# A change to a kernel

A Trainium2 kernel in Tile. Each change is traced through the code before it is run; then its result is given, and at the end why.

## The inputs

From the reference program:

~~~python
D_MODEL = 1024
BATCH = 1
SEQ = 2048
DEPTH = 2
GRID_W = 64
CTX_LEN = 256
N_EVEN = (DEPTH + 1) // 2
N_ODD = DEPTH // 2
NORM_EPS = 1e-6
SSD_WIDTH = D_MODEL
SSD_HEAD_DIM = 64
SSD_HEADS = SSD_WIDTH // SSD_HEAD_DIM
SSD_GROUPS = 4
SSD_STATE = 128
SSD_CONV = 5
SSD_CHUNK = 128
CONV_CH = SSD_WIDTH + 2 * SSD_GROUPS * SSD_STATE
S5_WIDTH = D_MODEL // 2
S5_GROUP = 16
S5_GROUPS = S5_WIDTH // S5_GROUP
S5_STATE = 64
DT_MIN = 1e-3
DT_MAX = 1e-1
EVEN_CUTS = [SSD_WIDTH, SSD_WIDTH + CONV_CH, SSD_WIDTH + CONV_CH + 2 * SSD_HEADS,
             SSD_WIDTH + CONV_CH + 2 * SSD_HEADS + S5_WIDTH]
EVEN_IN = EVEN_CUTS[-1] + S5_WIDTH
EVEN_OUT = SSD_WIDTH + S5_WIDTH
ATTN_HEAD_DIM = 64
ATTN_Q_HEADS = D_MODEL // ATTN_HEAD_DIM
ATTN_KV_HEADS = 4
ATTN_Q_BLOCK = 128
Q_W = ATTN_Q_HEADS * ATTN_HEAD_DIM
KV_W = ATTN_KV_HEADS * ATTN_HEAD_DIM
ODD_CUTS = [Q_W, Q_W + KV_W, Q_W + 2 * KV_W]
ODD_IN = 2 * Q_W + 2 * KV_W
ROPE_PAIRS = ATTN_HEAD_DIM // 4
ROPE_THETA = 10000.0
~~~

The reference program's inputs, by name, type and shape:

~~~text
x: float32 [1, 2048, 1024]
c: float32 [1, 1024]
ctx: float32 [1, 256, 1024]
c_ctx: float32 [1024]
ada_w: float32 [2, 1024, 3072]
ada_b: float32 [2, 3072]
ev_w_in: float32 [1, 1024, 4128]
ev_conv_w: float32 [1, 2048, 5]
ev_conv_b: float32 [1, 2048]
ev_dt_bias: float32 [1, 2, 16]
ev_a_log: float32 [1, 2, 16]
ev_d_ssd: float32 [1, 16]
ev_ssd_norm: float32 [1, 1024]
ev_lam_re: float32 [1, 2, 32, 64]
ev_lam_im: float32 [1, 2, 32, 64]
ev_log_step: float32 [1, 2, 32]
ev_b_re: float32 [1, 32, 64, 16]
ev_b_im: float32 [1, 32, 64, 16]
ev_c_re: float32 [1, 2, 32, 16, 64]
ev_c_im: float32 [1, 2, 32, 16, 64]
ev_d_s5: float32 [1, 512]
ev_glu_w: float32 [1, 512, 512]
ev_glu_b: float32 [1, 512]
ev_w_out: float32 [1, 1536, 1024]
od_w_in: float32 [1, 1024, 2560]
od_q_gain: float32 [1, 64]
od_k_gain: float32 [1, 64]
od_w_out: float32 [1, 1024, 1024]
final_gain: float32 [1024]
~~~

## The kernel

This version passes the check below. Parts that the changes do not touch are left out, as marked.

~~~python
import math
from contextlib import ExitStack
import concourse.bass as bass
import concourse.tile as tile
from concourse import mybir
from concourse._compat import with_exitstack
from concourse.masks import make_identity
F32 = mybir.dt.float32
F32R = mybir.dt.float32r
F16 = mybir.dt.float16
BF16 = mybir.dt.bfloat16
AF = mybir.ActivationFunctionType
# ... lines 13 to 16 left out
P = 128
DM = 1024
KC = DM // P
T = 2304
NCTX = 256
EPS = 1e-6
TB = [(0, 256), (256, 512), (768, 512), (1280, 512), (1792, 512)]
class Env:
    def __init__(self, ctx, tc, I, S):
        self.ctx, self.tc, self.nc, self.I, self.S = ctx, tc, tc.nc, I, S
def sub_lo(eng, lo, full, hi):
    eng.tensor_tensor(out=lo, in0=full, in1=hi.bitcast(F32), op=ALU.subtract)
def mm3(nc, ps, ah, al, bh, bl, n, first=True, last=True):
    for k in range(n):
        nc.tensor.matmul(ps, ah(k), bh(k), start=first and k == 0, stop=False)
        nc.tensor.matmul(ps, ah(k), bl(k), start=False, stop=False)
        nc.tensor.matmul(ps, al(k), bh(k), start=False, stop=last and k == n - 1)
# ... lines 34 to 46 left out
def modulation(E, parts, width, pool, wps, bufs=2, psbufs=1, ahead=None, bank=None):
    nc, I, S = E.nc, E.I, E.S
    jobs = [dict(layer=l, c=c, col=col) for l, c0, c1, col in parts for c in range(c0, c1, width)]
    n = width // P
    def fetch(j):
# ... lines 52 to 54 left out
        for ks in (slice(0, KC // 2), slice(KC // 2, KC)):
            nc.sync.dma_start(out=J["w"][:, ks], in_=I["ada_w"][J["layer"], b][:, ks, o:o + width])
# ... lines 57 to 59 left out
        J["ps"] = bank() if bank else wps.tile([P, 512], F32, tag="mod", name="modps", bufs=psbufs)
        for k in range(KC):
            nc.tensor.matmul(J["ps"][0:2, :width], E.sc[:, k, :], J["w"][:, k, :], start=(k == 0), stop=False)
        nc.tensor.matmul(J["ps"][0:2, :width], E.ident[0:2, 0:2], J["b"], start=False, stop=True)
    def rows(J):
        J["m"] = pool.tile([2, width], F32, tag="modr", name="modr")
        nc.scalar.activation(out=J["m"], in_=J["ps"][0:2, :width], func=AF.Copy)
# ... lines 67 to 79 left out
    def step(i):
# ... lines 81 to 83 left out
        if i + ahead < len(jobs):
            fetch(i + ahead)
    ahead = ahead or bufs
    for j in range(min(ahead, len(jobs))):
# ... lines 88 to 91 left out
def even_projections(E, last):
    nc, I, S, tc = E.nc, E.I, E.S, E.tc
    v, gp = nc.vector, nc.gpsimd
    NT = T // P
    with ExitStack() as ctx:
        AH, AL = [None] * len(TB), [None] * len(TB)
        for i in reversed(range(len(TB))):
            apool = ctx.enter_context(tc.tile_pool(name=f"ev_a{i}", bufs=1, reuse_waits="tile"))
            AH[i] = apool.tile([P, KC, TB[i][1]], F32R, tag=f"ah{i}", name=f"ah{i}")
            AL[i] = apool.tile([P, KC, TB[i][1]], F32R, tag=f"al{i}", name=f"al{i}")
# ... lines 102 to 112 left out
        def split(blk):
            wh = wpool.tile([P, KC, P], F32R, tag="wh", name="wh", bufs=4)
            wl = wpool.tile([P, KC, P], F32R, tag="wl", name="wl", bufs=4)
            for h, r in enumerate(raw.pop(blk)):
                ks = slice(h * KC // 2, (h + 1) * KC // 2)
                nc.scalar.activation(out=wh[:, ks], in_=r, func=AF.Copy)
                sub_lo(gp, wl[:, ks], r, wh[:, ks])
            return wh, wl
        def unit(w, i):
            n, m = TB[i][1], w[0].shape[2]
            ps = mps.tile([P, 512], F32, tag="mm", name="mmps")
            mm3(nc, ps[:m, :n], lambda k: w[0][:, k], lambda k: w[1][:, k],
                lambda k: AH[i][:, k, :], lambda k: AL[i][:, k, :], KC)
# ... lines 126 to 128 left out
        def run_later(keep=0):
            while len(later) > keep:
                later.pop(0)()
        def to_natural(pool, src, dst, t0, n, c0):
# ... lines 133 to 138 left out
            nc.sync.dma_start(out=dst[t0:t0 + n, c0:c0 + P].rearrange("(t p) c -> p t c", p=P),
                              in_=o[:, :n].rearrange("p (t c) -> p t c", c=P))
        ctx.enter_context(tc.manual_schedule())
        with tc.tile_pool(name="ev_st", bufs=2, reuse_waits="tile") as st:
            X = {}
# ... lines 144 to 152 left out
            def transposed(ti, q):
                i, t = where[ti]
                s = 1 if i == 0 else 0
                tk = slice(t * P, (t + 1) * P)
                x = X[ti]
                ks = slice(4 * q, 4 * q + 4)
                pt = tps.tile([P, 512], F32, tag="tp", name="tp")
                for k in range(4):
                    nc.tensor.transpose(pt[:, k * P:(k + 1) * P], x[:, (4 * q + k) * P:(4 * q + k + 1) * P], E.ident)
                a = st.tile([P, 4, P], F32, tag="a", name="a")
                for k in range(4):
                    kk = 4 * q + k
                    nc.scalar.activation(out=a[:, k], in_=pt[:, k * P:(k + 1) * P], func=AF.Identity,
# ... lines 166 to 172 stand in the diff
            load(2)
            norm(0)
            norm(1)
            W = [split(0)]
            fetch(1)
            ready = 0
            def prepare(n):
                nonlocal ready
                for _ in range(n):
                    if ready < 2 * NT:
                        ti, q = divmod(ready, 2)
                        if q == 0 and 1 < ti + 1 < NT:
                            norm(ti + 1)
                        transposed(ti, q)
                        if q and ti + 3 < NT:
# ... lines 188 to 190 left out
            for i, (t0, n) in enumerate(TB):
                for blk in range(4):
# ... lines 193 to 201 left out
                    nc.scalar.activation(out=o[:, :n], in_=ps[:, :n], func=AF.Copy)
                    nc.sync.dma_start(out=S["uT"][blk * P:(blk + 1) * P, t0:t0 + n], in_=o[:, :n])
                    later.append(lambda o=o, t0=t0, n=n, blk=blk: to_natural(st, o, S["un"], t0, n, blk * P))
# ... lines 205 to 211 left out
        def halo(r, n, prev):
            if prev is None:
# ... lines 214 to 218 left out
        def conv(r, cb, t0, n):
# ... lines 220 to 227 left out
            if cb < 8:
                later.append(lambda: to_natural(cpool, o, S["xn"], t0, n, cb * P))
            elif cb < 12:
                nc.sync.dma_start(out=S["bT"][(cb - 8) * P:(cb - 7) * P, t0:t0 + n], in_=o[:, :n])
                later.append(lambda: to_natural(cpool, o, S["bn"], t0, n, (cb - 8) * P))
            else:
                nc.sync.dma_start(out=S["cT"][(cb - 12) * P:(cb - 11) * P, t0:t0 + n], in_=o[:, :n])
        def time_step_weights():
# ... lines 236 to 238 left out
            nc.scalar.activation(out=w[0], in_=dr, func=AF.Copy)
            sub_lo(gp, w[1], dr, w[0])
            return w
        W = {blk + 4: W[blk] for blk in range(2)}
        for cb in range(16):
            w = W.pop(cb + 4)
            prev = None
            for i, (t0, n) in enumerate(TB):
# ... lines 247 to 255 left out
                nc.scalar.activation(out=r[:, 2:2 + n], in_=ps[:, :n], func=AF.Copy)
# ... lines 257 to 259 left out
                if i == 0 or i == len(TB) - 1:
                    gp.memset(r[:, n + 2:n + 4], 0.0)
                    conv(r, cb, t0, n)
                prev = (r, t0, n)
        for i in (2, 1, 0, 4, 3):
            t0, n = TB[i]
# ... lines 266 to 269 left out
            if i != 3:
                nc.scalar.dma_start(out=S["dtT"][:, t0:t0 + n], in_=o[0:32, :n])
    return lambda: nc.sync.dma_start(out=S["dtT"][:, TB[3][0]:TB[3][0] + TB[3][1]], in_=last[0:32])
NCH = T // P
BORDER = [1, 0] + list(range(NCH - 1, 1, -1))
def ssd_prepare(E, sp, bank):
    nc, I, S = E.nc, E.I, E.S
    W1 = NCH * 16
# ... lines 278 to 283 left out
    tile_ = lambda n: sp.tile([P, 2, NCH, 16], F32, tag=n, name=n)
# ... lines 285 to 291 left out
    H = 4
    parts = [(c, min(H, NCH - c), t) for c, t in zip(range(0, NCH, H), (q, dt, la, lnd, e))]
    raws = [fl(t)[0:32, :n * P] for _, n, t in parts]
    for (c0, n, _), raw in zip(parts, raws):
# ... lines 296 to 298 left out
    for (c0, n, _), raw in zip(parts, raws):
        ps = bank()[:, :n * 32].rearrange("p (c d h) -> p c d h", d=2, h=16)
# ... lines 301 to 332 left out
    for d in range(2):
        v.tensor_tensor(out=la[:, d], in0=dt[:, d], in1=ea[:, d].unsqueeze(1).to_broadcast([P, NCH, 16]), op=ALU.mult)
# ... lines 335 to 342 left out
        ps = bank()[:, :W1]
# ... lines 344 to 364 left out
        ps = bank()[:, :P]
# ... lines 366 to 374 left out
    def tile(self, i, shape, dt, name):
        return self.pool.tile(shape, dt, tag=f"g{i}", name=name)
# ... lines 377 to 383 left out
def row(w, k):
    return w[k // 2][:, k % 2]
def gate_weights(nc, slots, engines, dst, src, c0):
# ... lines 387 to 394 left out
    for k in range(0, n, 2):
        hi, lo = [w[k // 2] for w in dst]
        fetch(k + 2)
        raw = raws.pop(0)
        nc.scalar.activation(out=hi, in_=raw, func=AF.Copy)
        sub_lo(engines[k // 2 % len(engines)], lo, raw, hi)
# ... lines 401 to 403 left out
def ssd(E, keep, slots):
    nc, I, S, tc = E.nc, E.I, E.S, E.tc
    v, gp = nc.vector, nc.gpsimd
    NBK = 256
    hv = lambda t: t.rearrange("p (h q) -> p h q", q=64)
    with ExitStack() as outer:
        rp = outer.enter_context(tc.tile_pool(name="ssd_r", bufs=1, reuse_waits="tile"))
        Rall = rp.tile([P, 4, 2, NCH, 16], F32, tag="ssdr", name="ssdr")
        R = {n: Rall[:, i] for i, n in enumerate(("ef", "nb", "wst", "cd"))}
        AH, AL = [rp.tile([P, 2, KC, P], F32R, tag=n, name=n) for n in ("ah", "al")]
        ZW = [[halves(rp.tile([P, KC, 512], F32R, tag=n, name=n), KC) for n in ("zh0", "zl0")], []]
        xp = outer.enter_context(tc.tile_pool(name="ssd_x", bufs=2, reuse_waits="tile"))
        xq = outer.enter_context(tc.tile_pool(name="ssd_q", bufs=2, reuse_waits="tile"))
        zps = outer.enter_context(tc.tile_pool(name="ssd_z", bufs=2, space=PSUM, reuse_waits="tile"))
        outer.enter_context(tc.manual_schedule())
        ZP = {}
        def z_unit(c, j):
# ... lines 421 to 429 stand in the diff
            nc.sync.dma_start(out=x, in_=S["xn"][c * P:(c + 1) * P, :])
            C[c]["b"] = b = xp.tile([P, 512], F32, tag="b", name="b")
            nc.sync.dma_start(out=b, in_=S["bn"][c * P:(c + 1) * P, :])
            return x, b
        def load_bc(c):
            for n in ("bT", "cT"):
                C[c][n] = (xp if n == "bT" else xq).tile([P, 4, P], F32, tag=n, name=n)
                nc.sync.dma_start(out=C[c][n], in_=S[n][:, c * P:(c + 1) * P].rearrange("(g p) t -> p g t", p=P))
        def load_decays(h, pool):
            c, j = divmod(h, 2)
            shape = [P, 2, 8, P]
            if j == 0 and c % 2 == 0:
                t = rp.tile(shape, F32, tag="a", name="ac")
            else:
                t = pool.tile(shape, F32, tag=f"ac{j}", name="ac", bufs=1 + j)
            C[c]["ac"][j] = t
            for d in (1, 0):
                nc.sync.dma_start(out=t[:, d], in_=S["acs"][d, c:c + 1, 8 * j:8 * j + 8].broadcast_to([P, 8, P]))
        def mask(h, d):
            c, j = divmod(h, 2)
            t = C[c]["ac"][j][:, d]
# ... lines 451 to 453 left out
        def decays(h, d, i0=0, i1=8):
            c, j = divmod(h, 2)
            t = C[c]["ac"][j][:, d]
            for i in range(i0, i1):
                nc.scalar.activation(out=t[:, i], in_=t[:, i], func=AF.Exp, bias=R["nb"][:, d, c, 8 * j + i:8 * j + i + 1])
        def both(h):
            c, j = divmod(h, 2)
            t = C[c]["ac"][j]
# ... lines 462 to 467 left out
        def decay(d, c, sin):
            s = xq.tile([P, 1024], F32, tag="s", name="s")
            if sin is not None:
# ... lines 471 to 484 left out
        with ExitStack() as ctx:
            wp = ctx.enter_context(tc.tile_pool(name="sg_w", bufs=1, reuse_waits="tile"))
            sp = ctx.enter_context(tc.tile_pool(name="sg_s", bufs=1, reuse_waits="tile"))
            lp = ctx.enter_context(tc.tile_pool(name="sg_l", bufs=2, reuse_waits="tile"))
            yp = ctx.enter_context(tc.tile_pool(name="sg_y", bufs=2, reuse_waits="tile"))
            mps = ctx.enter_context(tc.tile_pool(name="sg_m", bufs=2, space=PSUM, reuse_waits="tile"))
            tps = ctx.enter_context(tc.tile_pool(name="sg_t", bufs=2, space=PSUM, reuse_waits="tile"))
# ... lines 492 to 519 stand in the diff
            cols = wp.tile([P, 16], F32, tag="cols", name="cols")
            nc.sync.dma_start(out=cols, in_=I["ev_cols"])
            load_s5(ORDER[0])
            gh, gl = E.w1
            nc.sync.dma_start(out=Rall.rearrange("p n d c h -> p n (d c h)"), in_=S["ssdr"])
            hb = wp.tile([P, 4], F32, tag="hb", name="hb")
# ... lines 526 to 533 stand in the diff
            def activate(n):
                uT = UT[n]
                yh = sp.tile([P, 4, NBK], F32R, tag="yh", name="yh")
                yl = sp.tile([P, 4, NBK], F32R, tag="yl", name="yl")
                GLU[n] = yh, yl
                ge = []
                for q in range(2):
# ... lines 541 to 545 left out
                    for k in range(2):
                        kk = 2 * q + k
                        v.scalar_tensor_tensor(out=uT[:, kk], in0=uT[:, kk], scalar=cols[:, kk:kk + 1],
                                               in1=pt[:, k * NBK:(k + 1) * NBK], op0=ALU.mult, op1=ALU.add)
                    ks = slice(2 * q, 2 * q + 2)
                    x = uT[:, ks].rearrange("p k t -> p (k t)")
                    t = lp.tile([P, 2 * NBK], F32, tag="ge", name="ge")
                    r = lp.tile([P, 2 * NBK], F32, tag="gr", name="gr")
                    v.tensor_scalar(out=r, in0=x, scalar1=100.0, scalar2=-100.0, op0=ALU.min, op1=ALU.max)
                    nc.scalar.activation(out=t, in_=r, func=AF.Square)
                    ge.append((x, t, r, ks))
                yield
                for x, t, r, ks in ge:
# ... lines 559 to 561 left out
                for x, t, r, ks in ge:
                    v.scalar_tensor_tensor(out=x, in0=t, scalar=1.0, in1=x, op0=ALU.add, op1=ALU.mult)
                    nc.scalar.activation(out=yh[:, ks], in_=uT[:, ks], func=AF.Copy)
                    sub_lo(v, yl[:, ks], uT[:, ks], yh[:, ks])
                    yield
            def glu_unit(n, o, gT, out_):
                yh, yl = GLU[n]
                ps = mps.tile([P, 512], F32, tag="mm", name="glu")
                os_ = slice(o * P, (o + 1) * P)
                mm3(nc, ps[:, :NBK], lambda k: row(uh, k)[:, os_], lambda k: row(ul, k)[:, os_],
                    lambda k: yh[:, k], lambda k: yl[:, k], 4)
                th = lp.tile([P, NBK], F32, tag="th", name="th")
                nc.scalar.activation(out=th, in_=ps[:, :NBK], func=AF.Tanh, scale=0.25, bias=hb[:, o:o + 1])
# ... lines 575 to 578 left out
            def load_sweep(k):
                if k < NCH - 1:
                    XB[k] = load_xb(BORDER[k])
                elif k < NCH + 1:
                    load_xb(k - (NCH - 1))
# ... lines 584 to 590 left out
            def sweep_step():
                if not sweep:
                    return
                k, c = sweep.pop(0)
                b, xw = XB.pop(k)
                s = nx.pop()
                for j in range(2):
                    state(sps, b, xw, s, sb[0] is None, j)
# ... lines 599 to 630 left out
            load_block(ORDER[1])
            for i, n in enumerate(ORDER):
                ahead = lambda j: ORDER[i + j] if i + j < NB_ else None
                gT = sp.tile([P, 4, NBK], F32, tag="gT", name="gT")
                act = activate(n)
                pre = ahead_steps() if i == NB_ - 1 else iter(())
                if i:
                    next(act)
                    if ahead(1) is not None:
                        load_s5(ahead(1))
                for o in range(4):
                    gate_unit(n, o, gT)
                    if i == 0 and o == ACT0:
                        next(act)
                        load_s5(ahead(1))
# ... lines 646 to 650 left out
                            weigh_sweep(o)
                    if o % 2 and i + o > 1:
                        sweep_step()
                    if o % 2 == 0:
                        stores()
                    if 2 < i < NB_ - 1 and o == 0:
                        next(z_w, None)
# ... lines 658 to 665 stand in the diff
                for o in range(4):
                    glu_unit(n, o, gT, o_)
                    stores()
                    next(pre, None)
                late.append(lambda n=n, o_=o_: nc.scalar.dma_start(
                    out=S["s5o"][:, n * NBK:(n + 1) * NBK].rearrange("(k p) t -> p k t", p=P), in_=o_))
# ... lines 672 to 677 left out
        with ExitStack() as ctx:
            yz = keep.enter_context(tc.tile_pool(name="ssd_k", bufs=2, side="right", reuse_waits="tile"))
            wp = ctx.enter_context(tc.tile_pool(name="so_w", bufs=1, reuse_waits="tile"))
            lp = ctx.enter_context(tc.tile_pool(name="so_l", bufs=2, reuse_waits="tile"))
            yp = ctx.enter_context(tc.tile_pool(name="so_y", bufs=2, reuse_waits="tile"))
            psum = ctx.enter_context(tc.tile_pool(name="so_p", bufs=2, space=PSUM, reuse_waits="tile"))
            stp = ctx.enter_context(tc.tile_pool(name="so_t", bufs=1, space=PSUM, reuse_waits="tile"))
# ... lines 685 to 693 stand in the diff
                    nc.sync.dma_start(out=C[c]["sb"], in_=S["sb"][c])
            def finish(c):
                D = C[c]
                v.scalar_tensor_tensor(out=D["y"], in0=D["y"], scalar=0.5, in1=D["z"], op0=ALU.mult, op1=ALU.mult)
            def norm(c):
                C[c]["r"] = rms_rstd(E, yz, C[c]["y"], DM, "yr", C[c]["z"])
            def scale(c):
                v.tensor_scalar(out=C[c]["y"], in0=C[c]["y"], scalar1=C[c]["r"], scalar2=None, op0=ALU.mult)
            def store(c, queue=nc.scalar):
                queue.dma_start(out=S["y"][c * P:(c + 1) * P, :], in_=C.pop(c)["y"])
            def scores(c):
                D = C[c]
# ... lines 706 to 708 left out
            def weights(h):
                c, j = divmod(h, 2)
                D = C[c]
# ... lines 712 to 714 left out
            def skip(c):
                D = C[c]
# ... lines 717 to 719 left out
            def z_store(c, j):
                D = C[c]
                if "z" not in D:
                    D["z"] = yz.tile([P, 1024], F32, tag="z", name="z")
                z, zp = D["z"][:, j * 512:(j + 1) * 512], ZP.pop((c, j))
                nc.scalar.activation(out=z, in_=zp, func=AF.Tanh, scale=0.5)
                v.scalar_tensor_tensor(out=z, in0=z, scalar=1.0, in1=zp, op0=ALU.add, op1=ALU.mult)
            def inner(c, j):
                D = C[c]
# ... lines 729 to 734 left out
            def across(c, j, sf):
                D = C[c]
                for d, st in ((0, sf), (1, D["sb"])):
                    if st is None:
# ... lines 739 to 744 left out
                    t = yp.tile([P, 512], F32, tag=f"yt{d}", name=f"yt{d}")
# ... lines 746 to 748 left out
            load_decays(1, lp)
            load_sb(0)
            load_decays(2, lp)
# ... lines 752 to 766 left out
            load_decays(3, lp)
            SF, TY = {0: None}, {}
            for h in range(NH + 1):
# ... lines 770 to 772 left out
                if j == 1 and c + 1 < NCH:
# ... lines 774 to 779 left out
                done = j == 1 and 0 <= c - 1 < NCH
# ... lines 781 to 785 left out
                if live and j == 0 and c + 1 < NCH:
# ... lines 787 to 790 left out
                    mask(h + 3, 1)
                for t in TY.pop(h - 1, ()):
                    cc, jj = divmod(h - 1, 2)
                    ys = C[cc]["y"][:, jj * 512:(jj + 1) * 512]
                    gp.tensor_tensor(out=ys, in0=ys, in1=t, op=ALU.add)
                if j == 1 and c + 1 < NCH:
                    skip(c + 1)
# ... lines 798 to 805 stand in the diff
                    z_store(*u)
                if done:
                    norm(c - 1)
                if live:
                    pd = inner(c, j)
                    if c + 1 < NCH:
                        state(stp, C[c]["b"], C[c]["xw"], SF[c + 1], SF[c] is None, j)
                    TY[h] = list(across(c, j, SF[c]))
                    ys = C[c]["y"][:, j * 512:(j + 1) * 512]
                    v.tensor_tensor(out=ys, in0=ys, in1=pd, op=ALU.add)
                    if h == NH - 3:
# ... lines 817 to 825 stand in the diff
            c = NCH - 1
            return [lambda: store(NCH - 2, nc.sync), lambda: (finish(c), norm(c)), lambda: scale(c), lambda: store(c)]
NG = 32
NK = T // 16
KCTX = NCTX // 16
ESZ = 31 * 16
def exp_accurate(nc, pool, x, out, shape):
# ... lines 833 to 846 left out
def two_pi_parts():
    rest, parts = 2 * math.pi, []
    for _ in range(3):
        e = math.frexp(rest)[1]
        c = math.floor(rest * 2.0 ** (8 - e)) * 2.0 ** (e - 8)
        parts.append(c)
        rest -= c
    return parts + [rest]
def cmul(eng, outr, outi, ar, ai, br, bi, t0, t1):
    tt = eng.tensor_tensor
    tt(out=t0, in0=ai, in1=bi, op=ALU.mult)
# ... lines 858 to 860 left out
    tt(out=outr, in0=outr, in1=t0, op=ALU.subtract)
# ... lines 862 to 864 left out
def s5_views(t, parts=S5R):
    R, o = {}, 0
    for n, w in parts:
# ... lines 868 to 871 left out
def s5_parameters(E):
    nc, I, S, tc = E.nc, E.I, E.S, E.tc
    v = nc.vector
    with tc.tile_pool(name="s5p", bufs=1, reuse_waits="tile") as sp:
# ... lines 876 to 910 left out
        den, f_r, f_i, am, t0, t1 = mk("den"), mk("f_r"), mk("f_i"), mk("am"), mk("t0"), mk("t1")
        v.tensor_tensor(out=den, in0=lr, in1=lr, op=ALU.mult)
        v.tensor_tensor(out=t0, in0=li, in1=li, op=ALU.mult)
        v.tensor_tensor(out=den, in0=den, in1=t0, op=ALU.add)
        v.reciprocal(den, den)
        v.tensor_scalar(out=am, in0=ar, scalar1=-1.0, scalar2=None, op0=ALU.add)
        v.tensor_tensor(out=t0, in0=am, in1=lr, op=ALU.mult)
        v.tensor_tensor(out=t1, in0=ai, in1=li, op=ALU.mult)
        v.tensor_tensor(out=f_r, in0=t0, in1=t1, op=ALU.add)
        v.tensor_tensor(out=f_r, in0=f_r, in1=den, op=ALU.mult)
        v.tensor_tensor(out=t0, in0=ai, in1=lr, op=ALU.mult)
        v.tensor_tensor(out=t1, in0=am, in1=li, op=ALU.mult)
        v.tensor_tensor(out=f_i, in0=t0, in1=t1, op=ALU.subtract)
# ... lines 924 to 947 left out
def s5(E, finish, slots):
    nc, I, S, tc = E.nc, E.I, E.S, E.tc
# ... lines 950 to 952 left out
    with ExitStack() as ctx:
        pp = ctx.enter_context(tc.tile_pool(name="s5par", bufs=1, reuse_waits="tile"))
        RT = pp.tile([P, sum(w for _, w in S5R[2:])], F32, tag="RT", name="RT")
        R = s5_views(RT, S5R[2:])
        uT = pp.tile([P, NG, 2, NK], F32, tag="s5uT", name="s5uT")
# ... lines 958 to 974 left out
        with tc.tile_pool(name="s5a", bufs=2, reuse_waits="tile") as sa, tc.tile_pool(name="s5b", bufs=3, space=PSUM, reuse_waits="tile") as bps:
# ... lines 976 to 979 left out
            U, US, BM, UV = {}, {}, {}, {}
            def load_u(bt):
                if bt < NB:
                    c0 = P * bt
                    U[bt] = [sa.tile([n, 16, P], F32, tag="u" + c, name="u" + c) for c, n in (("l", P), ("c", KCTX))]
                    for t, rows in zip(U[bt], (slice(NCTX, None), slice(0, NCTX))):
                        nc.sync.dma_start(out=t, in_=S["un"][rows, c0:c0 + P].rearrange("(k s) c -> k s c", s=16))
            def by_group(bt):
                if bt < NB:
                    US[bt] = []
                    for c, t in zip("lc", U.pop(bt)):
                        w = sa.tile([t.shape[0], 8, 16, 16], F32, tag="us" + c, name="us" + c)
                        nc.scalar.activation(out=w, in_=t.rearrange("k s (g j) -> k g s j", j=16), func=AF.Copy)
# ... lines 993 to 1000 left out
            def front_u(g):
                if g < NG:
                    us, gl = US[g // 8], g % 8
                    pu = bps.tile([P, 2, NK], F32, tag="pu", name="pu")
                    for sb in range(2):
                        bs = slice(sb * P, (sb + 1) * P)
                        nc.tensor.transpose(pu[:, sb, 0:KCTX], us[1][:, gl, bs], E.ident[:KCTX, :KCTX])
                        nc.tensor.transpose(pu[:, sb, KCTX:], us[0][:, gl, bs], E.ident)
                    v.tensor_copy(uT[:, g], pu)
            def front_b(g):
                if g < NG:
# ... lines 1012 to 1016 left out
                    nc.scalar.activation(out=UV[g], in_=pb, func=AF.Copy)
            def chunk_inputs(g):
                bT = UV.pop(g)
                pv = bps.tile([P, 2, NK], F32, tag="pv", name="pv", bufs=2)
                for ri in range(2):
                    for sb in range(2):
                        nc.tensor.matmul(pv[:, ri], bT[:, ri, sb], uT[:, g, sb], start=(sb == 0), stop=(sb == 1))
                vo = lambda a, lo, hi: V[a, lo:hi, :, g].rearrange("p k r -> p r k")
                nc.scalar.activation(out=vo(F, 1, NK + 1), in_=pv[F], func=AF.Copy)
# ... lines 1026 to 1053 left out
        ps = ctx.enter_context(tc.tile_pool(name="s5ps", bufs=2, space=PSUM, reuse_waits="tile"))
# ... lines 1055 to 1062 left out
        def load_tt(g, tt=None):
            if tt is None:
# ... lines 1065 to 1069 left out
        def within(g, py, tb):
            tt = TT[g]
            for sb in range(2):
                nc.tensor.matmul(py[:, tb], tt[:, sb, tb * P:(tb + 1) * P], uT[:, g, sb], start=(sb == 0), stop=(g in EARLY and sb == 1))
        def own_chunk(g):
# ... lines 1075 to 1078 left out
            nc.scalar.activation(out=uT[:, g], in_=py, func=AF.Copy)
        AHEAD = dict(zip(range(OWN0, NK - 1, 7), [*range(0, 20, 2), 17, *range(20, 28, 2)]))
        EARLY = set(AHEAD.values())
        with tc.tile_pool(name="s5s", bufs=2, reuse_waits="tile") as ss:
# ... lines 1083 to 1085 left out
            def inputs(q):
                for n, t in zip(("bbr", "bbi"), L48):
                    for a, o in ((F, 0), (B, 16), (slice(0, P), 32)):
                        nc.scalar.activation(out=t[a, :, o:o + 16], in_=R[n][a, 4 * q:4 * q + 4], func=AF.Copy)
# ... lines 1090 to 1094 left out
            def tables_mm(q):
                for g in (0, 2):
                    Q = ss.tile([48, 2, 272], F32, tag="Q", name="Q", bufs=2)
                    for gl in range(2):
                        pq = ps.tile([48, 272], F32, tag="pv", name="pq")
                        for ri in range(2):
                            nc.tensor.matmul(pq, L48[ri][:, g + gl], fl(CT[q][ri][:, g + gl], 0, 17), start=(ri == 0), stop=(ri == 1))
                        nc.scalar.activation(out=Q[:, gl], in_=pq, func=AF.Copy)
# ... lines 1103 to 1111 left out
            X = mps.tile([P, 4, 2, NG], F32, tag="scan", name="scan", bufs=1)
            for k, n in enumerate(("A1", "A2")):
                v.tensor_copy(X[:, k], R[n])
            for i in range(NK - 1):
                t0 = X[:, 2 + i % 2]
                t1 = ss.tile([P, 2, NG], F32, tag="t1", name="t1")
                v.tensor_tensor(out=t0, in0=V[:, i], in1=X[:, 0], op=ALU.mult)
                v.tensor_tensor(out=t1, in0=V[:, i][:, ::-1], in1=X[:, 1], op=ALU.mult)
                v.tensor_tensor(out=t0, in0=t0, in1=V[:, i + 1], op=ALU.add)
                v.tensor_tensor(out=V[:, i + 1], in0=t0, in1=t1, op=ALU.add)
# ... lines 1122 to 1129 left out
                if mods and i % 7 == 0:
                    mods.pop(0)()
            while mods:
                mods.pop(0)()
# ... lines 1134 to 1138 left out
        def states(q):
            H = sy.tile([P, 2, 4, NK], F32, tag="H", name="H")
            hin = lambda a, lo, hi, ri: V[a, lo:hi, ri, 4 * q:4 * q + 4].rearrange("p k g -> p g k")
            HQ[q] = H
            for ri in range(2):
                nc.scalar.activation(out=H[F, ri], in_=hin(F, 0, NK, ri), func=AF.Copy)
# ... lines 1145 to 1147 left out
        def outputs(g):
            q, gl = divmod(g, 4)
            H = HQ[q]
            py = ps.tile([P, 2, NK], F32, tag="pu", name="py")
            for tb in range(2):
                if g not in EARLY:
                    within(g, py, tb)
                for ri in range(2):
                    nc.tensor.matmul(py[:, tb], fl(CT[q][ri][:, gl], 8 * tb, 8 * tb + 8), H[:, ri, gl],
                                     start=(g in EARLY and ri == 0), stop=(ri == 1))
            yT = sy.tile([P, 2, NK], F32, tag="yT", name="yT")
            if g in EARLY:
                v.tensor_tensor(out=yT, in0=py, in1=uT[:, g], op=ALU.add)
            else:
                nc.scalar.activation(out=yT, in_=py, func=AF.Copy)
            return yT
        def back(g, yT):
            q, gl = divmod(g, 4)
            if gl == 0:
# ... lines 1167 to 1172 left out
            cs = slice(gl * 16, gl * 16 + 16)
            v.tensor_copy(yl[:, :, cs][:, ::-1], po[:, 0].rearrange("p a (t i) -> p (a t) i", i=16))
            nc.scalar.activation(out=yc[:, :, cs][:, ::-1], in_=po[0:KCTX, 1].rearrange("p a (t i) -> p (a t) i", i=16), func=AF.Copy)
            if gl == 3:
                c0 = 64 * q
                queue = nc.sync if g < NG - 1 else nc.scalar
                queue.dma_start(out=S["y5"][NCTX:, c0:c0 + 64].rearrange("(k s) c -> k s c", s=16), in_=yl)
                queue.dma_start(out=S["y5"][:NCTX, c0:c0 + 64].rearrange("(k s) c -> k s c", s=16), in_=yc)
        late = [g for g in range(NG - 4) if g not in EARLY]
        def gate_parts():
# ... lines 1183 to 1188 left out
            def split(k):
                for i, w in enumerate(E.w1):
                    w.append(slots.part(2 + 2 * k + i))
                nc.scalar.activation(out=hi[k], in_=raws[k], func=AF.Copy)
                sub_lo(gp, lo[k], raws[k], hi[k])
            yield 5
            fetch(0)
            fetch(1)
            for k in range(4):
                yield SPLITS[k]
                split(k)
                if k < 2:
# ... lines 1201 to 1207 stand in the diff
        when = next(weights)
        load_tt(late.pop(0))
        next(steps)
        load_tt(late.pop(0))
        for _ in states(0):
            pass
        prev, nxt = None, iter(())
        for g in range(NG):
# ... lines 1216 to 1219 left out
            if g not in EARLY and late:
                load_tt(late.pop(0))
# ... lines 1222 to 1238 left out
def split_raw(nc, eng, hi, lo, raw):
    nc.scalar.activation(out=hi, in_=raw, func=AF.Copy)
    sub_lo(eng, lo, raw, hi)
def even_output_odd_projections(E, finish, keep):
    nc, I, S, tc = E.nc, E.I, E.S, E.tc
    v, gp = nc.vector, nc.gpsimd
    NT = T // P
    with ExitStack() as ctx:
        tp = ctx.enter_context(tc.tile_pool(name="od_r", bufs=2, reuse_waits="tile"))
        sp = ctx.enter_context(tc.tile_pool(name="od_s", bufs=2, reuse_waits="tile"))
        mps = ctx.enter_context(tc.tile_pool(name="od_p", bufs=5, space=PSUM, reuse_waits="tile"))
        tps = ctx.enter_context(tc.tile_pool(name="od_t", bufs=3, space=PSUM, reuse_waits="tile"))
        xp = ctx.enter_context(tc.tile_pool(name="eo_x", bufs=2, reuse_waits="tile"))
        ep = ctx.enter_context(tc.tile_pool(name="eo_w", bufs=1, reuse_waits="tile"))
        ctx.enter_context(tc.manual_schedule())
        X, Y, AB = {}, {}, {}
# ... lines 1255 to 1266 left out
        def split_s5(i):
            ch, cl, o = AB[i][2:]
            nc.scalar.activation(out=ch, in_=o, func=AF.Copy)
            sub_lo(gp, cl, o, ch)
        def transpose_y(i, q):
            if q == 0:
                for w in range(2):
                    AB[i][w] = sp.tile([P, KC, P], F32R, tag=("ah", "al")[w], name="yT")
# ... lines 1275 to 1278 left out
            ks = slice(4 * q, 4 * q + 4)
            p4 = pt.rearrange("p (k t) -> p k t", t=P)
            nc.scalar.activation(out=AB[i][0][:, ks], in_=p4, func=AF.Copy)
            sub_lo(v, AB[i][1][:, ks], p4, AB[i][0][:, ks])
# ... lines 1283 to 1300 left out
        vm = tp.tile([P, 2, NT], F32, tag="vm", name="vm", bufs=1)
        def fetch_w(b, k, tag):
            if tag is None:
# ... lines 1304 to 1320 left out
        def split_e(j):
            c, k = pieces[j]
            eh, el = EW[c, k] = [ep.tile([P, 2, 512], F32R, tag=f"{n}{c}{k}", name="e" + n) for n in "hl"]
            raw = RAW.pop(j)
# ... lines 1325 to 1327 left out
            for i in range(2):
                g = cols[:, k + i:k + i + 1]
                nc.scalar.activation(out=eh[:, i], in_=raw[:, i], func=AF.Copy, scale=g)
# ... lines 1331 to 1339 left out
        def out_e(i, c):
            ah, al, ch, cl, _ = AB[i]
            po = mps.tile([P, 512], F32, tag="mm", name="mm")
            mm3(nc, po, lambda k: ah[:, k] if k < 8 else ch[:, k - 8], lambda k: al[:, k] if k < 8 else cl[:, k - 8],
                lambda k: EW[c, k - k % 2][0][:, k % 2], lambda k: EW[c, k - k % 2][1][:, k % 2], 12)
            return po
        def residual(i, c, po):
# ... lines 1347 to 1351 left out
            if c:
                nc.sync.dma_start(out=S["h"][i * P:(i + 1) * P, :], in_=X.pop(i))
# ... lines 1354 to 1362 left out
        def rotate(ps, nh, tab, ss):
# ... lines 1364 to 1366 left out
            if tab is None:
# ... lines 1368 to 1377 left out
        def store_split(t1, nb, dst, eng=nc.sync):
# ... lines 1379 to 1384 left out
            nc.scalar.activation(out=hi[:, :w], in_=pt[:, :w], func=AF.Copy)
            sub_lo(v, lo[:, :w], pt[:, :w], hi[:, :w])
            def store():
                for d, t in zip(dst, (hi, lo)):
                    eng.dma_start(out=d, in_=t[:, :w].bitcast(F32).rearrange("p (b t) -> p b t", b=d.shape[1]))
            if eng is nc.sync:
# ... lines 1391 to 1402 left out
        def prepare_norm(ti):
            x, cs = XS[ti]
            if ti < 2:
                ah, al = [ep.tile([P, KC, P], F32R, tag=f"{n}0{8 + 2 * ti}", name="a" + n) for n in "hl"]
            else:
                ah, al = [sp.tile([P, KC, P], F32R, tag="a" + n, name="a" + n) for n in "hl"]
            r = rms_rstd(E, tp, x.rearrange("p (k c) -> p k c", c=P), DM, "hr", al)
            v.tensor_scalar(out=x, in0=x, scalar1=r, scalar2=None, op0=ALU.mult)
            AS[ti] = (ah, al)
            if cs is not None:
# ... lines 1413 to 1416 left out
        def prepare_transpose(ti, q):
            s = 0 if ti * P >= NCTX else 1
            x, _ = XS[ti]
            ah, al = AS[ti]
# ... lines 1421 to 1429 left out
            ks = slice(4 * q, 4 * q + 4)
            nc.scalar.activation(out=ah[:, ks], in_=a, func=AF.Copy)
            sub_lo(v, al[:, ks], a, ah[:, ks])
        def run_later(keep=0):
            while len(later) > keep:
                later.pop(0)()
# ... lines 1436 to 1478 left out
        for i in range(NT - 2):
# ... lines 1480 to 1534 left out
        for ti in range(NT):
# ... lines 1536 to 1539 left out
            ah, al = AS[ti]
# ... lines 1541 to 1576 left out
            for b in range(2):
# ... lines 1578 to 1588 left out
                if ti + 1 == NT:
                    next(scale, None)
            for b in range(2):
# ... lines 1592 to 1596 left out
                if b == 0 and ti + 1 < NT:
# ... lines 1598 to 1603 left out
DCH = (6, 4)
# ... lines 1605 to 1609 left out
NS = T // P
# ... lines 1611 to 1635 left out
def odd_attention(E, out):
    nc, I, S, tc = E.nc, E.I, E.S, E.tc
    v, gp = nc.vector, nc.gpsimd
    with ExitStack() as ctx:
        kp = ctx.enter_context(tc.tile_pool(name="at_k", bufs=2, side="right", reuse_waits="tile"))
        sp = ctx.enter_context(tc.tile_pool(name="at_l", bufs=2, reuse_waits="tile"))
        vp = ctx.enter_context(tc.tile_pool(name="at_v", bufs=1, reuse_waits="tile"))
        pp = ctx.enter_context(tc.tile_pool(name="at_x", bufs=2, reuse_waits="tile"))
# ... lines 1644 to 1655 left out
        KS = [(kp if kv < 2 else sp).tile([P, T], F32R, tag=f"KS{kv}", name=f"KS{kv}", bufs=1) for kv in range(NKV)]
# ... lines 1657 to 1670 left out
        def values(i):
# ... lines 1672 to 1674 left out
            nc.scalar.activation(out=vv[:, :, 0:64], in_=x, func=AF.Copy, scale=E.vscale[:, 0:1])
# ... lines 1676 to 1699 left out
        UN = {}
# ... lines 1701 to 1731 left out
        def d_step(u, b):
            T = UN[u]["T", b] = pp.tile([P, 2 * DCH[b], P], F16, tag=f"T{b}", name="T", bufs=2)
            nc.sync.dma_start_transpose(out=T, in_=UN[u]["nat", b].rearrange("p a c -> p (a c)"))
# ... lines 1735 to 1739 left out
        def split_step(u):
            hi, lo = [pp.tile([P, TCH, P], F16, tag=n, name=n, bufs=2) for n in ("hi", "lo")]
            pt = UN[u]["pt"]
            nc.scalar.activation(out=hi, in_=pt, func=AF.Copy)
# ... lines 1744 to 1747 left out
        def pv_step(u, g):
# ... lines 1749 to 1753 left out
            for k in range(n):
                c = c0 + k
                if g < 2:
                    hi, lo = [UN[u]["T", g][:, i * n + k, :] for i in range(2)]
# ... lines 1758 to 1766 left out
        def pv_end(u):
# ... lines 1768 to 1777 left out
            nc.scalar.activation(out=R[:, hh, 0:129], in_=pv[:, 0:129], func=AF.Copy)
# ... lines 1779 to 1791 left out
        def finish(qt, w):
# ... lines 1793 to 1795 left out
            def tr(q):
# ... lines 1797 to 1803 left out
                ks = slice(4 * q, 4 * q + 4)
                p4 = pt.rearrange("p (k t) -> p k t", t=P)
                nc.scalar.activation(out=F["oh"][:, ks], in_=p4, func=AF.Copy)
                sub_lo(v, F["ol"][:, ks], p4, F["oh"][:, ks])
# ... lines 1808 to 1823 left out
            def end(c):
                h, cs = F["h"], slice(c * 512, (c + 1) * 512)
                nc.scalar.activation(out=h[:, cs], in_=h[:, cs], func=AF.Copy, scale=F["r"])
# ... lines 1827 to 1832 left out
            for k, f in zip(at, [lambda: tr(0), lambda: tr(1)] + products + [norm, lambda: end(0), lambda: end(1), store]):
# ... lines 1834 to 1844 left out
        for i in range(-2 * NTH, (NU + 2) * NTH):
# ... lines 1846 to 1867 left out
            if b == 1 and live(u):
                lower_step(u)
            if small:
                small.pop(0)()
            for f in todo.pop((u, b), []):
                f()
        for k in sorted(todo):
# ... lines 1875 to 1881 stand in the diff
    "q": (16, NKV, P, 2, 2, P), "kh": (256, T), "kl": (256, T), "v": (T, 256), "sg": (2048, 1024),
}
@with_exitstack
def tile_hybrid(ctx, tc, I, out, phases=None, preload=None, dumps=None):
    nc = tc.nc
    on = lambda p: phases is None or p in phases
    dpool = ctx.enter_context(tc.tile_pool(name="scratch", bufs=1, space=DRAM, reuse_waits="tile"))
    S = {k: dpool.tile(list(s), F32, tag=k, name=k) for k, s in SCRATCH.items()}
    for k, ap in (preload or {}).items():
        nc.sync.dma_start(out=S[k], in_=ap)
    E = Env(ctx, tc, I, S)
    const = ctx.enter_context(tc.tile_pool(name="const", bufs=1, reuse_waits="tile"))
    E.const = const
    E.ident = const.tile([P, P], F32, tag="ident", name="ident")
    make_identity(nc, E.ident)
    E.mhalf = const.tile([P, 1], F32, tag="mhalf", name="mhalf")
    nc.gpsimd.memset(E.mhalf, -0.5)
    E.vscale = const.tile([P, 2], F32, tag="vscale", name="vscale")
    E.sc = const.tile([P, KC, 2], F32, tag="sc", name="sc")
    E.col0 = const.tile([P, 2, KC, 2], F32, tag="col0", name="col0")
    E.col1 = const.tile([P, 2, KC, 2], F32, tag="col1", name="col1")
# ... lines 1903 to 1919 left out
    with tc.tile_pool(name="dts", bufs=1, side="right", reuse_waits="tile") as dts:
# ... lines 1921 to 1928 left out
    if on("N") and not on("S"):
        with tc.tile_pool(name="mod_s", bufs=2, reuse_waits="tile") as mp, tc.tile_pool(name="mod_p", bufs=2, space=PSUM, reuse_waits="tile") as mps:
            for f in late_modulation(E, mp, mps):
                f()
    if on("B") and not on("S"):
        with tc.tile_pool(name="pr_s", bufs=1, reuse_waits="tile") as mp, tc.tile_pool(name="pr_p", bufs=2, space=PSUM, reuse_waits="tile") as mps:
            for _ in ssd_prepare(E, mp, lambda: mps.tile([P, 288], F32, tag="pv", name="prep")):
                pass
    with ExitStack() as keep:
        last = ssd(E, keep, slots) if on("B") else [lambda: None] * 3
        early.close()
        if on("C"):
# ... lines 1941 to 1958 left out
def _prep(inputs):
# ... lines 1960 to 1984 left out
    L["ev_cols"] = np.concatenate([f["ev_d_s5"][0].reshape(4, P), f["ev_glu_b"][0].reshape(4, P),
                                   f["ev_ssd_norm"][0].reshape(8, P)]).T
# ... lines 1987 to 2011 left out
~~~

## The check

Each version is built for the chip and then run in the instruction-level simulator with its race detector on. The run must end, and the outputs must be finite and agree with the reference within bounds. A version can fail by a data race, a semaphore race, a deadlock, NaN or inf, wrong values, a read of memory that it has not written, or a refusal by the build. The simulator fills memory that was never written with NaN and refuses most reads of bytes that still belong to an earlier tile. Tile gives a tile its slot at its first write; tiles of one tag take their slots in the order in which the code first writes them, while other ready work may be reordered; a deadlock over slots is found when the kernel is built.

## Change 1, to the kernel above

~~~diff
--- before.py
+++ after.py
@@ -166,7 +166,11 @@
                                          scale=E.col0[:, 1, kk, s:s + 1], bias=E.col0[:, 0, kk, s:s + 1])
                 v.tensor_copy(AH[i][:, ks, tk], a)
                 sub_lo(v, AL[i][:, ks, tk], a, AH[i][:, ks, tk])
-                nc.sync.dma_start(out=S["aT"][ks, :, ti * P:(ti + 1) * P].rearrange("k p t -> p k t"), in_=a)
+                if ti >= NT - 2:
+                    nc.sync.dma_start(out=S["a"][ti - NT + 2][:, ks], in_=a)
+                    return
+                for n, t in (("ah", AH), ("al", AL)):
+                    nc.sync.dma_start(out=S[n][ti][:, ks], in_=t[i][:, ks, tk].bitcast(F32))
             for ti in range(2):
                 load(ti, nc.scalar)
             fetch(0, nc.scalar)
@@ -421,9 +425,9 @@
             ZP[c, j] = zps.tile([P, 512], F32, tag="z", name="zp")
             mm3(nc, ZP[c, j], lambda k: AH[:, c % 2, k], lambda k: AL[:, c % 2, k], lambda k: row(ZW[j][0], k),
                 lambda k: row(ZW[j][1], k), KC)
-        def split_chunk(a, c):
-            nc.scalar.activation(out=AH[:, c % 2], in_=a, func=AF.Copy)
-            sub_lo(v, AL[:, c % 2], a, AH[:, c % 2])
+        def load_split(parts, c):
+            for n, t in zip(("ah", "al"), parts):
+                nc.sync.dma_start(out=t[:, c % 2].bitcast(F32), in_=S[n][c])
         C = {c: {"ac": [None, None], "sb": None} for c in range(NCH)}
         def load_xb(c):
             C[c]["x"] = x = xq.tile([P, 1024], F32, tag="x", name="x")
@@ -492,28 +496,27 @@
             sps = ctx.enter_context(tc.tile_pool(name="sg_p", bufs=2, space=PSUM, reuse_waits="tile"))
             AT, YT, UT, GLU = {}, {}, {}, {}
             def load_block(n):
-                a = rp.tile([P, 2, KC, P], F32, tag="a", name="a")
-                for c in range(2):
-                    t0 = n * NBK + c * P
-                    nc.sync.dma_start(out=a[:, c], in_=S["aT"][:, :, t0:t0 + P].rearrange("k p t -> p k t"))
-                AT[n] = a
+                if n % 2 == 0:
+                    AT[n] = AH, AL
+                else:
+                    AT[n] = [p.tile([P, 2, KC, P], F32R, tag=t, name=t) for p, t in ((rp, "a"), (sp, "a2"))]
+                for c in (2 * n, 2 * n + 1):
+                    load_split(AT[n], c)
             def load_s5(n):
                 tb = slice(n * NBK, (n + 1) * NBK)
                 YT[n] = []
                 for t in range(2):
-                    yt = yp.tile([P, 512], F32, tag="y5", name="y5", bufs=4)
+                    yt = yp.tile([P, 512], F32, tag="y5", name="y5", bufs=2)
                     nc.sync.dma_start(out=yt, in_=S["y5"][n * NBK + t * P:n * NBK + (t + 1) * P, :])
                     YT[n].append(yt)
                 UT[n] = yp.tile([P, 4, NBK], F32, tag="uT", name="uT")
                 nc.sync.dma_start(out=UT[n], in_=S["uT"][:, tb].rearrange("(k p) t -> p k t", p=P))
-            def split_block(n):
-                a = AT.pop(n)
-                for c in range(2):
-                    split_chunk(a[:, c], c)
             NB_ = T // NBK
             ORDER = list(reversed(range(NB_)))
+            AT[ORDER[0]] = AH, AL
             for c, a in enumerate(E.a):
-                split_chunk(a, c)
+                nc.scalar.activation(out=AH[:, c], in_=a, func=AF.Copy)
+                sub_lo(v, AL[:, c], a, AH[:, c])
             uh, ul = [halves(wp.tile([P, 4, 512], F32R, tag=n, name=n), 4) for n in ("uh", "ul")]
             for _ in gate_weights(nc, slots, (gp,), (uh, ul), I["glu_w"], 0):
                 pass
@@ -526,8 +529,8 @@
             def gate_unit(n, o, gT):
                 ps = mps.tile([P, 512], F32, tag="mm", name="mm")
                 os_ = slice(o * P, (o + 1) * P)
-                mm3(nc, ps[:, :NBK], lambda k: row(gh, k)[:, os_], lambda k: row(gl, k)[:, os_], lambda k: AH[:, :, k],
-                    lambda k: AL[:, :, k], KC)
+                mm3(nc, ps[:, :NBK], lambda k: row(gh, k)[:, os_], lambda k: row(gl, k)[:, os_], lambda k: AT[n][0][:, :, k],
+                    lambda k: AT[n][1][:, :, k], KC)
                 th = lp.tile([P, NBK], F32, tag="th", name="th")
                 nc.scalar.activation(out=th, in_=ps[:, :NBK], func=AF.Tanh, scale=0.5)
                 v.scalar_tensor_tensor(out=gT[:, o], in0=th, scalar=1.0, in1=ps[:, :NBK], op0=ALU.add, op1=ALU.mult)
@@ -658,8 +661,6 @@
                     next(pre, None)
                 for _ in act:
                     pass
-                if ahead(1) is not None:
-                    split_block(ahead(1))
                 if ahead(2) is not None:
                     load_block(ahead(2))
                 o_ = sp.tile([P, 4, NBK], F32, tag="so", name="so")
@@ -685,9 +686,6 @@
             dvec = wp.tile([P, 16], F32, tag="dvec", name="dvec")
             nc.sync.dma_start(out=dvec, in_=I["d_ssd"].broadcast_to([P, 16]))
             NH = 2 * NCH
-            def load_a(c):
-                C[c]["a"] = lp.tile([P, KC, P], F32, tag="a", name="a", bufs=1)
-                nc.sync.dma_start(out=C[c]["a"], in_=S["aT"][:, :, c * P:(c + 1) * P].rearrange("k p t -> p k t"))
             def load_sb(c):
                 if c != BORDER[0]:
                     C[c]["sb"] = slots.tile(c % 2, [P, 1024], F32, "sbl")
@@ -798,8 +796,6 @@
                 if on(h + 2):
                     decays(h + 2, 1)
                     decays(h + 2, 0)
-                if j == 0 and 1 < c + 1 < NCH:
-                    split_chunk(C[c + 1]["a"], c + 1)
                 if j == 1 and 0 <= c - 2:
                     store(c - 2)
                 for u in [u for u in ZP if u[0] <= c]:
@@ -817,9 +813,8 @@
                         z_store(c + 1, 0)
                 if on(h + 4):
                     load_decays(h + 4, lp)
-                if j == 0 and c + 2 < NCH:
-                    load_a(c + 2)
                 if j == 1 and c + 2 < NCH:
+                    load_split((AH, AL), c + 2)
                     load_xb(c + 2)
                     load_bc(c + 2)
                     load_sb(c + 2)
@@ -1201,7 +1196,7 @@
                     fetch(k + 2)
             for c in (NCH - 2, NCH - 1):
                 E.a.append(slots.raw((P, KC, P)))
-                nc.sync.dma_start(out=E.a[-1], in_=S["aT"][:, :, c * P:(c + 1) * P].rearrange("k p t -> p k t"))
+                nc.sync.dma_start(out=E.a[-1], in_=S["a"][c - NCH + 2])
             yield NG
         E.w1, E.a = ([], []), []
         weights = gate_parts()
@@ -1875,7 +1870,7 @@
             for f in todo[k]:
                 f()
 SCRATCH = {
-    "aT": (KC, P, T), "uT": (512, T), "un": (T, 512), "xn": (T, 1024), "bn": (T, 512),
+    "a": (2, P, KC, P), "ah": (NCH, P, KC, P), "al": (NCH, P, KC, P), "uT": (512, T), "un": (T, 512), "xn": (T, 1024), "bn": (T, 512),
     "bT": (512, T), "cT": (512, T), "dtT": (32, T),
     "gate": (2, 2, DM), "acs": (2, NCH, 16, P), "y": (T, 1024), "sb": (NCH, P, 1024), "s5o": (512, T),
     "ssdr": (P, 4, 2 * NCH * 16), "E": (NG, 16, ESZ), "s5r": (P, sum(w for _, w in S5R)), "y5": (T, 512), "h": (T, 1024),
~~~

### Trace

1. The diff, hunk by hunk.
- `transposed`: the store to `S["aT"]` is replaced. Tiles `ti >= NT - 2` store fp32 `a` to `S["a"]` and return; all others store `AH`/`AL` slices to `S["ah"][ti]`, `S["al"][ti]`.
- `split_chunk` becomes `load_split(parts, c)`, two sync DMAs into slot `c % 2`.
- `load_block`: even `n` fills `AH, AL`; odd `n` fills rp tag `a` and new sp tag `a2`. `y5` goes from 4 bufs to 2. `split_block` goes; `E.a` is split inline.
- `gate_unit` reads `AT[n]` instead of `AH, AL`.
- The `split_block(ahead(1))` call goes.
- `load_a` and its lp tag `a` go.
- The mid-loop `split_chunk(C[c + 1]["a"], c + 1)` goes.
- `load_split((AH, AL), c + 2)` is added at `j == 1`.
- `E.a` is loaded from `S["a"]`.
- `SCRATCH`: `aT` is replaced by `a`, `ah`, `al`.

2. Shapes of the new stores. T = 2304 and P = 128, so NT = NCH = 18. `S["ah"][ti][:, ks]` is [128, 4, 128]; `t[i][:, ks, tk]` is also [128, 4, 128], viewed as F32. At ti = 0, q = 0 it fills k 0..3 and at q = 1 k 4..7, so both halves of chunk 0 are written. At ti = 16 and 17, `S["a"][0]` and `S["a"][1]` take [128, 4, 128] from `a`, matching the extent (2, P, KC, P). The DMAs touch SBUF and DRAM only and do not cast. Shapes close.

3. Does the early `return` skip work? In the printed hunk the store was the last statement of `transposed`; the next line, `for ti in range(2):`, is at the outer level. The split into `AH[i]`, `AL[i]` stands before the branch, so the projections still get tiles 16 and 17. Nothing but the `ah`/`al` store is skipped.

4. Which DRAM rows exist afterwards? The loop over `("ah", AH), ("al", AL)` runs for ti = 0..15 only. `S["a"]` holds 16 and 17. `S["ah"][16]`, `S["ah"][17]`, `S["al"][16]` and `S["al"][17]` get nothing here. The names `ah` and `al` enter `SCRATCH` in this diff, and no other hunk writes them; lines outside the diff are unchanged. Every read therefore needs its c checked against 0..15.

5. Reads in the gate phase. NB_ = 9, ORDER = 8, 7, ..., 0. Block 8 is not loaded by `load_block`: `AT[ORDER[0]] = AH, AL` is filled from `E.a`, which reads `S["a"][c - NCH + 2]`, index 0 for c = 16 and 1 for c = 17. `load_block(ORDER[1])` is n = 7, c = 14 and 15. The last is n = 0, c = 0 and 1. All lie in 0..15, so this phase reads written rows.

6. Do the block buffers overwrite live data? At i = 0, block 8 uses `AH, AL` in four `gate_unit` calls, then `load_block(6)` writes `AH, AL`. The write comes after those matmuls in program order, and Tile tracks that write after read. At i = 1, block 7 reads the `a`/`a2` tiles; `load_block(5)` then asks for the same single slots, and their release depends only on block 7's own loads and gate matmuls, all earlier. At i = 6, n = 2, `load_block(0)` fills `AH, AL` with chunks 0 and 1, used at i = 8. Alternation holds: even blocks in one pair, odd in the other. No cycle appears.

7. Does `rp` tag `a` clash with `load_decays`? That function takes rp tag `a`, [128, 2, 8, 128] F32, for j = 0 and even c; the F32R tile has the same 8192 bytes per partition. The last `a` of a block is n = 1, read at i = 7. The line that first calls `load_decays(0, ...)` is left out; under the old code that slot also served block loads up to the split at the end of i = 7. Nothing printed puts the decay tile before that point.

8. `y5` with two slots: `load_s5` allocates two 512-column tiles. At i = 0 it is called after `next(act)` for `ahead(1)`, and for later i also after `next(act)`. The first `yield` of `activate` comes after both q passes, where the pt results are consumed. The lines that read `YT` are left out (541 to 545), so whether both tiles are spent before the yield cannot be shown; the printed order suits two.

9. Space. `a2` adds 8192 bytes in sp; `y5` drops 2 × 2048 = 4096, a net 4096 bytes in that phase. Tag `a` in lp of the second phase is removed, saving 4096 there. The pool totals are left out, so no sum can be formed.

10. Operand legality. `AT[n][0][:, :, k]` on `AH` or a [128, 2, 8, 128] tile is [128, 2, 128], 256 columns, the same shape as before; output `ps[:, :NBK]` is 256 fp32, within one 2 KiB bank. `load_split` writes the F32R tile through an F32 view with no cast, so issue from sync is legal: the Trainium skill ties casting and accumulating DMAs to GpSimd, and this one does neither.

11. Reads in the output phase. The added line, shown behind its unchanged condition, is
`if j == 1 and c + 2 < NCH:` / `load_split((AH, AL), c + 2)`.
NH = 36, and h runs to 36 with `c, j = divmod(h, 2)`. First trip h = 1: c = 0, loads chunk 2. Middle trip h = 17: c = 8, loads chunk 10. At h = 29: c = 14, c + 2 = 16 < 18, so the DMA reads `S["ah"][16]` and `S["al"][16]`. At h = 31: c = 15, it reads `S["ah"][17]` and `S["al"][17]`. Step 4 showed that none of those rows is ever written.

12. Can the unwritten rows be harmless or ordered away? The removed `load_a(c + 2)` read `S["aT"]` for c + 2 up to 17, where tiles 16 and 17 had been stored; now they exist only as raw `S["a"]`. The split of `E.a` at the start of `ssd` writes only SBUF `AH, AL`, which `load_block(6)` overwrites, and prints no store back to DRAM. The two DMAs issue on every schedule. `z_unit` reads `AH[:, c % 2, k]` for its chunk; its result goes through `z_store` and `finish` into `y` for chunks 16 and 17, so if the read itself were let through, NaN would follow through matmul and Tanh.

13. Slot reuse for that load: chunk c + 2 goes to slot c % 2, whose previous occupant is chunk c. At j == 1, h = 2c + 1, `z_store(*u)` for `u[0] <= c` already stands earlier, so the `z_unit` calls of chunk c precede. This place orders correctly for chunks 2..15.

14. Weighing. The certain fault is the load of chunks 16 and 17 from `S["ah"]` and `S["al"]`, whose writer was cut off by `ti >= NT - 2` and `return`. It is met at h = 29, at the DMA, before any arithmetic. The unshown space total and the `y5` consumption are only possible faults. NaN in the output is the later face of the same fault. The forecast is a failure by a read of memory that was never written.

Verdict before the run: it reads memory that it has not written, or goes out of bounds (chance of passing: 4 in 100).

### Result

The version produced NaN or inf.

~~~text
NonfiniteError: ah_58 has 131072 nan elements, 100%
~~~

## Trying a fix

Step 11 found this with step 4: `S["ah"][16]`, `S["al"][16]` and row 17 are read unwritten. The message's 131072 equals 128 × 8 × 128, one chunk; it gives no chunk number. Without the `return`, both forms are stored for 16 and 17.

~~~diff
--- before.py
+++ after.py
@@ -169,5 +169,4 @@
                 if ti >= NT - 2:
                     nc.sync.dma_start(out=S["a"][ti - NT + 2][:, ks], in_=a)
-                    return
                 for n, t in (("ah", AH), ("al", AL)):
                     nc.sync.dma_start(out=S[n][ti][:, ks], in_=t[i][:, ks, tk].bitcast(F32))
~~~

Every chunk 0 to 17 now has both halves of `S["ah"]` and `S["al"]` written before `ssd` loads them, while `E.a` keeps its raw copy. The patch adds eight stores and no tile, so space stays the same. The stores read split slices that are already complete. The remaining risk is a fault in the left-out lines, such as an early `z_unit`, that the NaN hid; it weighs little. Chance of passing: 90 in 100.

The patched version passed the check.

The pass confirms that the missing stores of chunks 16 and 17 were the fault, and that no second fault lay behind it for the check; the patched version was not run on a chip. The patch cures the fault. It gives up only the skip of the split stores for the last two tiles, which now store both raw and split forms. No order is added, and the printed code shows no other place to mend.

## Why change 1 failed

The code decides the case: every chunk that a loader reads from a scratch tensor needs a store to that same name. In the earlier kernel `S["aT"]` was stored for every `ti`, and `load_a` read it there; that protected the last two chunks. A chip would be harmed too, since the matmuls of `z_unit` would take whatever those DRAM bytes hold; the failing version was not run on a chip.

The trace in hindsight. Steps 4 and 11 decided it: stores stop at ti = 15, while the load at h = 29 reads chunk 16. The recount agrees: 29 = 2 × 14 + 1 and 14 + 2 = 16.

The cause was right, but the kind of failure that step 14 and the verdict forecast, a read of memory never written, was not the kind reported. The run reports NaN or inf, and its message names `ah_58`, not a kernel output.

Steps 7 to 9 left doubts that rested on left-out lines. The patched version kept those buffers and passed, which settles the `y5`, slot and space doubts for the check.

To carry over. When a change replaces one scratch tensor by several and skips stores for some indices, run every later loader to its last trip and match each index read with a store to the same name, including loaders in a later phase.
